# A change to a kernel

A Trainium2 kernel in Tile. Each change is traced through the code before it is run; then its result is given, and at the end why.

## The inputs

From the reference program:

~~~python
D_MODEL = 1024
BATCH = 1
SEQ = 512
DEPTH = 1
HEAD_DIM = 64
FOX_HEADS = 4
FOX_W = FOX_HEADS * HEAD_DIM
CONV_W = 256
CONV_K = 3
MLSTM_HEADS = 4
MLSTM_W = MLSTM_HEADS * HEAD_DIM
MLSTM_CHUNK = 64
SWA_Q_HEADS = 8
SWA_KV_HEADS = 2
SWA_W = SWA_Q_HEADS * HEAD_DIM
SWA_KV_W = SWA_KV_HEADS * HEAD_DIM
WINDOW = 128
Q_BLOCK = 128
REL_BUCKETS = 32
REL_MAX_DIST = 128
N_BRANCH = 4
D_FF = -(-8 * D_MODEL // (3 * 256)) * 256
EPS = 1e-6
SPLIT_SIZES = (FOX_W, FOX_W, FOX_W, FOX_HEADS,
               CONV_W, CONV_W, CONV_W,
               MLSTM_W, MLSTM_W, MLSTM_W, MLSTM_HEADS, MLSTM_HEADS, MLSTM_W,
               SWA_W, SWA_KV_W, SWA_KV_W,
               N_BRANCH * D_MODEL)
IN_COLS = sum(SPLIT_SIZES)
kernel_name = 'hybrid_fox_conv_mlstm_swa_block'
_drawn_inputs = setup_inputs
def setup_inputs(seed: int = 0) -> dict:
    key = jax.random.key(seed)
    ks = jax.random.split(key, 24)
    def nrm(k, shape, scale):
        return jax.random.normal(k, shape, jnp.float32) * scale
    return {
        'x': nrm(ks[0], (BATCH, SEQ, D_MODEL), 1.0),
        'rel_bias': nrm(ks[1], (REL_BUCKETS, SWA_Q_HEADS), 0.5),
        'attn_norm': 1.0 + nrm(ks[2], (DEPTH, D_MODEL), 0.05),
        'w_in': nrm(ks[3], (DEPTH, D_MODEL, IN_COLS), D_MODEL ** -0.5),
        'fox_f_bias': 3.0 + nrm(ks[4], (DEPTH, FOX_HEADS), 1.0),
        'fox_q_gain': 1.0 + nrm(ks[5], (DEPTH, HEAD_DIM), 0.05),
        'fox_k_gain': 1.0 + nrm(ks[6], (DEPTH, HEAD_DIM), 0.05),
        'conv_w': nrm(ks[7], (DEPTH, CONV_K, CONV_W), CONV_K ** -0.5),
        'mlstm_i_bias': nrm(ks[8], (DEPTH, MLSTM_HEADS), 0.1),
        'mlstm_f_bias': 4.0 + nrm(ks[9], (DEPTH, MLSTM_HEADS), 1.0),
        'mlstm_h_gain': 1.0 + nrm(ks[10], (DEPTH, MLSTM_W), 0.05),
        'swa_q_gain': 1.0 + nrm(ks[11], (DEPTH, HEAD_DIM), 0.05),
        'swa_k_gain': 1.0 + nrm(ks[12], (DEPTH, HEAD_DIM), 0.05),
        'swa_sinks': nrm(ks[13], (DEPTH, SWA_Q_HEADS), 1.0),
        'w_fox_out': nrm(ks[14], (DEPTH, FOX_W, D_MODEL), FOX_W ** -0.5),
        'w_conv_out': nrm(ks[15], (DEPTH, CONV_W, D_MODEL), CONV_W ** -0.5),
        'w_mlstm_out': nrm(ks[16], (DEPTH, MLSTM_W, D_MODEL), MLSTM_W ** -0.5),
        'w_swa_out': nrm(ks[17], (DEPTH, SWA_W, D_MODEL), SWA_W ** -0.5),
        'w_merge_out': nrm(ks[18], (DEPTH, D_MODEL, D_MODEL), D_MODEL ** -0.5),
        'ffn_norm': 1.0 + nrm(ks[19], (DEPTH, D_MODEL), 0.05),
        'w_gate': nrm(ks[20], (DEPTH, D_MODEL, D_FF), D_MODEL ** -0.5),
        'w_up': nrm(ks[21], (DEPTH, D_MODEL, D_FF), D_MODEL ** -0.5),
        'w_down': nrm(ks[22], (DEPTH, D_FF, D_MODEL), D_FF ** -0.5),
    }
def setup_inputs(seed=0):
    import zlib
    import numpy as np
    out = dict(_drawn_inputs(seed))
    spreads = {}
    factors = {'fox_q_gain': 7.141,
     'fox_k_gain': 7.031,
     'mlstm_i_bias': 64.0,
     'mlstm_h_gain': 4.112,
     'swa_q_gain': 8.0,
     'swa_k_gain': 8.0,
     'swa_sinks': 200.0,
     'rel_bias': 3.178}
    for name, (base, spread) in spreads.items():
        noise = np.random.default_rng([zlib.crc32(name.encode()), seed]).standard_normal(out[name].shape)
        drawn = base * np.exp(spread * noise) if base else spread * noise
        out[name] = __import__('jax').numpy.asarray(drawn.astype(out[name].dtype))
    for name, factor in factors.items():
        out[name] = (out[name] * factor).astype(out[name].dtype)
    return out
~~~

## The kernel

This version passes the check below. Parts that the changes do not touch are left out, as marked.

~~~python
from contextlib import ExitStack
import concourse.bass as bass
import concourse.tile as tile
from concourse import mybir
from concourse.masks import make_identity
from concourse._compat import with_exitstack
F32 = mybir.dt.float32
F32R = mybir.dt.float32r
BF16 = mybir.dt.bfloat16
AF = mybir.ActivationFunctionType
ALU = mybir.AluOpType
PSUM = bass.MemoryType.PSUM
DRAM = bass.MemoryType.DRAM
P = 128
D = 1024
NT = 512
NB = NT // P
KO = D // P
HD = 64
DFF = 2816
FB = DFF // P
EPS = 1e-6
NEG = -1.0e30
BIG = 3.0e38
LW = 384
FOX_H, ML_H, SWA_H, SWA_KV = 4, 4, 8, 2
NV = 396
MG0, FF0, DN0 = 65, 73, 117
MG_ORDER = (0, 4, 1, 5, 2, 6, 3, 7)
C_AN, C_FN, C_FQ, C_FK, C_SQ, C_SK, C_HG, C_CW, C_GB = 0, 8, 16, 17, 18, 19, 20, 22, 28
N_COL = 29
TUNE = {
    "n_s": 59, "n_wk": 11, "w_raw": 4, "w_buf": 4, "w_ahead": 4, "mm": 4,
    "norm_lag": 18, "fox_p": 6, "fox_t": 4, "fox_v": 6, "swa_p": 10, "swa_t": 3, "swa_v": 5, "swa_d": 0,
    "ml_p": 4, "ml_v": 3, "ml_n": 8, "warm": 7, "xn_0": 3, "xn_p": 3,
}
@with_exitstack
def kernel_body(
    ctx: ExitStack,
    tc: tile.TileContext,
    xT: bass.AP,
    cols: bass.AP,
    sinks: bass.AP,
    rel_bias: bass.AP,
    onehot: bass.AP,
    w_tok: bass.AP,
    w_str: bass.AP,
    outT: bass.AP,
):
    nc = tc.nc
    const = ctx.enter_context(tc.tile_pool(name="const", bufs=1))
    big = ctx.enter_context(tc.tile_pool(name="big", bufs=1))
    psum = ctx.enter_context(tc.tile_pool(name="psum", bufs=1, space=PSUM))
    dram = ctx.enter_context(tc.tile_pool(name="dram", bufs=1, space=DRAM))
    N_S, N_WK = TUNE["n_s"], TUNE["n_wk"]
    W_RAW, W_BUF, W_AHEAD = TUNE["w_raw"], TUNE["w_buf"], TUNE["w_ahead"]
    def s_tile(name, dt=F32):
        return big.tile([P, NT], dt, tag="s", name=name, bufs=N_S)
    def wk(name, dt=F32):
        return big.tile([P, NT], dt, tag="wk", name=name, bufs=N_WK)
    def ps_mm(name):
        return psum.tile([P, NT], F32, tag="mm", name=name, bufs=TUNE["mm"])
    def ps_at(name):
        return psum.tile([P, NT], F32, tag="at", name=name, bufs=8 - TUNE["mm"])
    def small(name, n):
        return big.tile([P, n], F32, tag=f"sm{n}", name=name, bufs=4)
    nc.scalar.preload_act_table_set("natural_log_exp_and_others")
    col = const.tile([P, N_COL], F32, name="col")
    xc, wr = [], []
    for ko in range(KO):
        xc.append(wk(f"xc{ko}"))
        nc.sync.dma_start(xc[ko], xT[ko * P:(ko + 1) * P, :])
        if ko % 2 == 0:
            wr.append(big.tile([P, 2 * NV], F32, tag="wraw", name=f"wnr{ko}", bufs=W_RAW))
            if ko == 0:
                nc.sync.dma_start(col, cols)
                nc.sync.dma_start(wr[0][:, 0:NV], w_tok[0, :, 0:NV])
                nc.sync.dma_start(wr[0][:, NV:], w_tok[0, :, NV:])
            else:
                nc.sync.dma_start(wr[-1], w_tok[ko // 2])
    ident = const.tile([P, P], F32, name="ident")
    make_identity(nc, ident)
    ident_bf = const.tile([P, P], BF16, name="ident_bf")
    nc.gpsimd.tensor_copy(ident_bf, ident)
    ones = const.tile([P, 2], F32, name="ones")
    nc.gpsimd.memset(ones, 1.0)
    ones_r = const.tile([P, P], F32R, name="ones_r")
    nc.gpsimd.memset(ones_r.bitcast(F32), 1.0)
    blk = const.tile([P, P], F32R, name="blk")
# ... lines 90 to 92 left out
    mask_f = const.tile([P, P], F32, name="mask_f")
# ... lines 94 to 98 left out
    mask_bf = const.tile([P, P], BF16, name="mask_bf")
    nc.gpsimd.tensor_copy(mask_bf, mask_f)
    qgain = const.tile([P, 2], F32, name="qgain")
    nc.gpsimd.tensor_scalar(qgain[:, 0:1], col[:, C_FQ:C_FQ + 1], HD ** -0.5, None, op0=ALU.mult)
    nc.gpsimd.tensor_scalar(qgain[:, 1:2], col[:, C_SQ:C_SQ + 1], HD ** -0.5, None, op0=ALU.mult)
    def nc_table(name):
        tc.keep_in_program_order(nc.scalar.preload_act_table_set(name))
    def mm3(out, a, b, start, stop):
        nc.tensor.matmul(out, a[0], b[0], start=start, stop=False)
        nc.tensor.matmul(out, a[0], b[1], start=False, stop=False)
        nc.tensor.matmul(out, a[1], b[0], start=False, stop=stop)
    def split(hi, lo, src):
        nc.scalar.copy(hi, src)
        nc.vector.tensor_tensor(lo, src, hi.bitcast(F32), op=ALU.subtract)
    def scaled_split(hi, lo, src, scale):
        nc.scalar.activation(hi, src, AF.Copy, scale=scale)
        nc.vector.scalar_tensor_tensor(
            lo, src, scale, hi.bitcast(F32), op0=ALU.mult, op1=ALU.subtract)
    def rsqrt(v, out, y0, t):
        nc.scalar.activation(t, v, AF.Ln)
        nc.scalar.activation(y0, t, AF.Exp, scale=-0.5)
        nc.scalar.activation(t, y0, AF.Square)
        nc.vector.scalar_tensor_tensor(t, t, -0.5, v, op0=ALU.mult, op1=ALU.mult)
        nc.vector.scalar_tensor_tensor(out, t, 1.5, y0, op0=ALU.add, op1=ALU.mult)
    order = list(range(MG0)) + [MG0 + d for d in MG_ORDER]
    n_w = len(order)
    stream = {"raw": 0, "split": 0, "raws": [], "ready": []}
    def w_load():
        i = stream["raw"]
        if i < n_w:
            stream["raw"] = i + 1
            raw = big.tile([P, 2 * NT], F32, tag="wraw", name=f"wr{i}", bufs=W_RAW)
            nc.sync.dma_start(raw, w_str[order[i]])
            stream["raws"].append(raw)
    def w_split():
        i = stream["split"]
        if i >= n_w:
            return
        stream["split"] = i + 1
        while stream["raw"] <= min(i + W_RAW - 1, n_w - 1):
            w_load()
        hi = big.tile([P, 2 * NT], F32R, tag="whi", name=f"wh{i}", bufs=W_BUF)
        lo = big.tile([P, 2 * NT], F32R, tag="wlo", name=f"wl{i}", bufs=W_BUF)
        split(hi, lo, stream["raws"][i])
        for h in (slice(0, NT), slice(NT, 2 * NT)):
            stream["ready"].append((hi[:, h], lo[:, h]))
    def w_take():
        while len(stream["ready"]) <= W_AHEAD and stream["split"] < n_w:
            w_split()
        return stream["ready"].pop(0)
    def w_blk(w, j, n=P):
        return w[0][:, j * n:(j + 1) * n], w[1][:, j * n:(j + 1) * n]
    background, deferred = [], []
    pace = {"period": 4, "count": 0}
    def later(steps, fn):
        deferred.append([steps, fn])
    def bg():
        while background:
            try:
                next(background[0])
                return
            except StopIteration:
                background.pop(0)
    def tick():
        for d in deferred:
            d[0] -= 1
        due = [d for d in deferred if d[0] <= 0]
        for d in due:
            deferred.remove(d)
            d[1]()
        pace["count"] += 1
        if pace["count"] >= pace["period"] and not deferred:
            pace["count"] = 0
            bg()
    def flush(keep=0):
        while deferred:
            deferred.pop(0)[1]()
        while len(background) > keep:
            bg()
# ... lines 178 to 180 left out
    for _ in range(TUNE["warm"]):
        nc.tensor.matmul(pw, warm[:, 0:P], warm, start=True, stop=True)
    xg = []
    ssq = wk("ssq")
    ps_n = [ps_at(f"psn{t}") for t in range(NB)]
    for ko in range(KO):
        g = col[:, C_AN + ko:C_AN + ko + 1]
# ... lines 188 to 191 left out
        if ko % 2 == 0:
            wnh = big.tile([P, 2 * NV], F32R, tag="whi", name=f"wnh{ko}", bufs=W_BUF)
            wnl = big.tile([P, 2 * NV], F32R, tag="wlo", name=f"wnl{ko}", bufs=W_BUF)
# ... lines 195 to 199 left out
        for t in range(NB):
            tb = slice(t * P, (t + 1) * P)
            mm3(ps_n[t][:, 0:NV], (xh[:, tb], xl[:, tb]), (wh, wl), ko == 0, ko == KO - 1)
        if ko == 0:
            nc.scalar.activation(ssq, xc[ko], AF.Square)
        else:
            sq = wk(f"xsq{ko}")
            nc.scalar.activation(sq, xc[ko], AF.Square)
# ... lines 208 to 210 left out
    rcol = const.tile([P, NB], F32, name="rcol")
    def norm_rows(ssq, r_out, epsv_out, tag):
        pv = (ps_mm if tag == "a" else ps_at)(f"pv_{tag}")
        h, l = wk(f"sh_{tag}", F32R), wk(f"sl_{tag}", F32R)
        nc.vector.tensor_copy(h, ssq)
        nc.vector.tensor_tensor(l, ssq, h.bitcast(F32), op=ALU.subtract)
        nc.tensor.matmul(pv, ones_r, h, start=True, stop=False)
        nc.tensor.matmul(pv, ones_r, l, start=False, stop=True)
        v = wk(f"v_{tag}")
        nc.vector.tensor_scalar(v, pv, 1.0 / D, EPS, op0=ALU.mult, op1=ALU.add)
        if epsv_out is not None:
            nc.vector.tensor_scalar(epsv_out, v, EPS, None, op0=ALU.mult)
        rsqrt(v, r_out, wk(f"y0_{tag}"), wk(f"t_{tag}"))
# ... lines 224 to 231 left out
    snk = const.tile([P, SWA_H], F32, name="snk")
    nc.sync.dma_start(snk, bass.AP(sinks.tensor, sinks.offset, [[0, P], [1, SWA_H]]))
    rb = const.tile([33, SWA_H], F32, name="rb")
# ... lines 235 to 238 left out
    nsnk = const.tile([P, SWA_H], F32, name="nsnk")
# ... lines 240 to 247 left out
        r1 = rcol[:, t:t + 1]
# ... lines 249 to 255 left out
    d_rows = dram.tile([12, NT], F32, name="d_rows")
    acol = const.tile([P, NB, 4], F32, name="acol")
    negc, negm, gexp = [], [], []
    def bcast_row(name, row, part=P):
        t = s_tile(name)
        nc.scalar.dma_start(t, bass.AP(d_rows.tensor, d_rows.offset + row * NT, [[0, P], [1, NT]]))
        return t
# ... lines 263 to 276 left out
        on = wk("g_on")
# ... lines 278 to 302 left out
    def ml_rows():
        for hh in range(ML_H):
            negm.append(bcast_row(f"negm{hh}", 4 + hh))
        for p in range(2):
            t = s_tile(f"gexp{p}")
            for j in range(2):
                nc.scalar.dma_start(
                    t[j * HD:(j + 1) * HD],
                    bass.AP(d_rows.tensor, d_rows.offset + (8 + 2 * p + j) * NT, [[0, HD], [1, NT]]))
            gexp.append(t)
    d_line = dram.tile([SWA_H, LW], F32, name="d_line")
    biasw = []
    def swa_bias_line():
        pl = ps_at("pl")
        nc.tensor.matmul(pl[0:SWA_H, 0:LW], rb, oh, start=True, stop=True)
        ln = wk("ln")
        nc.vector.tensor_copy(ln[0:SWA_H, 0:LW], pl[0:SWA_H, 0:LW])
        nc.scalar.dma_start(d_line, ln[0:SWA_H, 0:LW])
        yield
    def swa_bias_load():
        for i in range(4):
            t = s_tile(f"bw{i}")
            nc.scalar.dma_start(
                t.rearrange("p (h k) -> p h k", h=2),
                bass.AP(d_line.tensor, d_line.offset + 2 * i * LW,
                        [[1, P], [LW, 2], [1, 256]]))
            biasw.append(t)
    xn = []
    def normed_input(ko):
        t = wk(f"xs{ko}")
        nc.sync.dma_start(t, xT[ko * P:(ko + 1) * P, :])
        nc.gpsimd.tensor_tensor(t, t, rb_, op=ALU.mult)
        h, l = s_tile(f"xnh{ko}", F32R), s_tile(f"xnl{ko}", F32R)
        scaled_split(h, l, t, col[:, C_AN + ko:C_AN + ko + 1])
        xn.append((h, l))
    def proj(name, moving=None):
        ps = ps_mm(name)
        mv = moving or xn
        for ko in range(KO):
            if ko % 4 == 0:
                w = w_take()
            mm3(ps, w_blk(w, ko % 4), mv[ko], ko == 0, ko == KO - 1)
            tick()
        return ps
    def rev(t):
        n = t.shape[-1]
        return bass.AP(t.tensor, t.offset + P - 1, [t.ap[0], [P, n // P], [-1, P]])
    def q_stack(name, src, scale=1.0, falling=False):
        out = []
        for j in range(2):
# ... lines 353 to 364 left out
        return out
    def k_stack(name, src):
        out = []
        for j in range(2):
            own, oth = slice(j * HD, j * HD + HD), slice(HD - j * HD, P - j * HD)
            a, b = s_tile(f"{name}a{j}", F32R), s_tile(f"{name}b{j}", F32R)
            nc.scalar.copy(a[own], src[own])
            nc.vector.tensor_copy(a[oth], a.bitcast(F32)[own])
            nc.vector.tensor_tensor(b[own], src[own], a.bitcast(F32)[own], op=ALU.subtract)
            nc.vector.tensor_copy(b[oth], b.bitcast(F32)[own])
            out.append((a, b))
        return out
    def head_normed(name, ps, gain, eps, then):
        qg, sq = s_tile(f"{name}g"), s_tile(f"{name}s")
        nc.scalar.activation(sq, ps, AF.Square)
        nc.scalar.activation(qg, ps, AF.Copy, scale=gain)
        s2 = sum_split(name, sq)
        later(TUNE["norm_lag"], lambda: head_normed_rest(name, qg, sq, s2, eps, then))
    def sum_split(name, sq):
        h, l = s_tile(f"{name}u", F32R), s_tile(f"{name}w", F32R)
        nc.vector.tensor_copy(h, sq)
        nc.gpsimd.tensor_tensor(l, sq, h.bitcast(F32), op=ALU.subtract)
        return h, l
    def head_sums(pm, s2):
        nc.tensor.matmul(pm, blk, s2[0], start=True, stop=False)
        nc.tensor.matmul(pm, blk, s2[1], start=False, stop=True)
    def head_normed_rest(name, qg, sq, s2, eps, then):
        pm = ps_at(f"{name}m")
        head_sums(pm, s2)
        v, y0 = wk(f"{name}v"), wk(f"{name}y")
        if eps is None:
            nc.vector.tensor_scalar(v, pm, 1.0 / HD, EPS, op0=ALU.mult, op1=ALU.add)
        else:
            nc.vector.scalar_tensor_tensor(v, pm, 1.0 / HD, eps, op0=ALU.mult, op1=ALU.add)
        rsqrt(v, sq, y0, sq)
        nc.gpsimd.tensor_tensor(qg, qg, sq, op=ALU.mult)
        then(qg)
    y = {}
    def pt_split(name, src, n):
        h, l = wk(f"{name}h", F32R), wk(f"{name}l", F32R)
        split(h[:, 0:n], l[:, 0:n], src)
        return h, l
    def staged(items, *stages):
        for i in range(len(items) + max(lag for lag, _ in stages)):
            for lag, fn in reversed(stages):
                if 0 <= i - lag < len(items):
                    fn(*items[i - lag])
            yield
# ... lines 413 to 431 left out
        def transposes(h, b):
            c0, n = b * P, NT - b * P
            pt = ps_at(f"ft{h}_{b}")
            for qt in range(b, NB):
                nc.tensor.transpose(
                    pt[:, (qt - b) * P:(qt - b + 1) * P], prob[h, qt][:, c0:c0 + P], ident)
            trans[h, b] = pt_split(f"fx{h}_{b}", pt[:, 0:n], n)
# ... lines 439 to 458 left out
    def swa_attention():
        ysw = []
        for g in range(SWA_KV):
            t = [big.tile([P, 2, NT], F32R, tag="ysw", name=f"ys{n}{g}", bufs=4) for n in "hl"]
# ... lines 463 to 465 left out
        def keys(b):
            return (0, 1) if b == 0 else ((b - 1) * P, 2)
# ... lines 468 to 504 left out
        def transposes(b, g):
            pp = prob.pop((b, g))
            for kk in range(keys(b)[1]):
                pt = ps_at(f"sx{b}_{g}_{kk}")
                for e in range(4):
                    c0 = (e % 2) * 256 + kk * P
                    nc.tensor.transpose(pt[:, e * P:(e + 1) * P], pp[e // 2][:, c0:c0 + P], ident)
                trans[b, g, kk] = pt_split(f"sy{b}_{g}_{kk}", pt, NT)
        def values(b, g):
            k0, nk = keys(b)
            po = ps_at(f"so{b}_{g}")
            for kk in range(nk):
                vv = vs[k0 // P + kk][:, g * P:(g + 1) * P]
                th = trans.pop((b, g, kk))
                nc.tensor.matmul(po, vv, th[0], start=kk == 0, stop=False)
                nc.tensor.matmul(po, vv, th[1], start=False, stop=kk == nk - 1)
            tmp, ys = wk(f"sv{b}_{g}"), wk(f"sw{b}_{g}")
            nc.scalar.copy(tmp[0:HD], po[HD:P])
            pov, tmv = (t.rearrange("p (i j t) -> p i j t", i=2, j=2) for t in (po, tmp))
            ysv = ys[:, 0:256].rearrange("p (i t) -> p i t", i=2)
            for j in range(2):
                nc.vector.tensor_tensor(ysv[j * HD:(j + 1) * HD], pov[0:HD, :, j, :], tmv[0:HD, :, j, :], op=ALU.add)
            yh, yl = ysw[g]
            ysr = bass.AP(ysv.tensor, ysv.offset + P - 1, [ysv.ap[0], ysv.ap[1], [-1, P]])
            split(yh[:, :, b * P:(b + 1) * P], yl[:, :, b * P:(b + 1) * P], ysr)
        items = [(b, g) for b in range(NB) for g in range(SWA_KV)]
        yield from staged(items, (0, scores), (TUNE["swa_t"], transposes), (TUNE["swa_v"], values))
    def ml_attention(pair):
        weights, outs, hs = {}, {}, {}
        def scores(h, b):
            q2, (ka, kb) = mq[h // 2][h % 2], mk[h // 2][h % 2]
            c0, n = b * P, NT - b * P
            ps = ps_at(f"ms{h}_{b}")
            nc.tensor.matmul(ps[:, 0:n], ka[:, c0:c0 + P], q2[:, c0:NT], start=True, stop=False)
            nc.tensor.matmul(ps[:, 0:n], kb[:, c0:c0 + P], q2[:, c0:NT], start=False, stop=True)
            e = wk(f"me{h}_{b}")
            nc.vector.tensor_scalar(e[:, 0:n], negm[h][:, c0:NT], acol[:, b, h:h + 1], 0.0,
                                    op0=ALU.add, op1=ALU.min)
            nc.scalar.activation(e[:, 0:n], e[:, 0:n], AF.Exp)
            nc.gpsimd.affine_select(
# ... lines 545 to 548 left out
        def values(h, b):
            p = h // 2
            c0, n = b * P, NT - b * P
            if b == 0:
                outs[h] = ps_at(f"mo{h}")
            po, th, vv = outs[h], weights.pop((h, b)), vm[b]
            mm3(po[:, c0:NT], (vv[0][:, h * P:(h + 1) * P], vv[1][:, h * P:(h + 1) * P]),
                (th[0][:, 0:n], th[1][:, 0:n]), b == 0, b == NB - 1)
            if b < NB - 1 or h % 2 == 0:
                return
            pe, po = outs[h - 1], outs[h]
            dn, hh, sq = wk(f"mdn{p}"), wk(f"mh{p}"), wk(f"msq{p}")
            nc.scalar.activation(dn[0:HD], pe[HD:P], AF.Abs)
            nc.scalar.activation(dn[HD:P], po[0:HD], AF.Abs)
            nc.vector.tensor_tensor(dn, dn, gexp[p], op=ALU.max)
            for t in range(NB):
                nc.vector.reciprocal(dn[:, t * P:(t + 1) * P], dn[:, t * P:(t + 1) * P])
            nc.vector.tensor_tensor(hh[0:HD], pe[0:HD], dn[0:HD], op=ALU.mult)
            nc.vector.tensor_tensor(hh[HD:P], po[HD:P], dn[HD:P], op=ALU.mult)
            nc.scalar.activation(sq, hh, AF.Square)
            hs[p] = (dn, hh, sq, sum_split(f"ms{p}", sq))
        def normed(h, b):
            if b < NB - 1 or h % 2 == 0:
                return
            p = h // 2
            dn, hh, sq, s2 = hs[p]
            pm = ps_at(f"mpm{p}")
            head_sums(pm, s2)
            v = wk(f"mv{p}")
            nc.vector.tensor_scalar(v, pm, 1.0 / HD, EPS, op0=ALU.mult, op1=ALU.add)
            rsqrt(v, sq, dn, sq)
            nc.vector.scalar_tensor_tensor(hh, hh, col[:, C_HG + p:C_HG + p + 1], sq, op0=ALU.mult, op1=ALU.mult)
            nc.vector.scalar_tensor_tensor(hh, mo[p], 1.0, hh, op0=ALU.add, op1=ALU.mult)
# ... lines 582 to 589 left out
    for n in (6, 14, 22, 30, 38):
        later(n, lambda: next(gr, None))
    later(40, lambda: next(bl, None))
    for ko in range(KO):
        later(TUNE["xn_0"] + TUNE["xn_p"] * ko, lambda ko=ko: normed_input(ko))
    for p in range(2):
        ps = proj(f"pfk{p}", xg)
        head_normed(f"fk{p}", ps, col[:, C_FK:C_FK + 1], epsv, lambda k, p=p: fk.append(k_stack(f"fk{p}", k)))
        ps = proj(f"pfq{p}", xg)
        head_normed(f"fq{p}", ps, qgain[:, 0:1], epsv, lambda q, p=p: fq.append(q_stack(f"fq{p}", q)))
    for p in range(2):
        ps = proj(f"pcu{p}")
        u = wk(f"cu{p}")
        nc.scalar.copy(u, ps)
        ps = proj(f"pcc{p}")
        z = wk(f"cz{p}")
        nc.vector.tensor_tensor(z, ps, u, op=ALU.mult)
# ... lines 607 to 613 left out
        ps = proj(f"pcb{p}")
        nc.vector.tensor_tensor(u, ps, u, op=ALU.mult)
        yh, yl = s_tile(f"ych{p}", F32R), s_tile(f"ycl{p}", F32R)
        split(yh, yl, u)
        y["conv"].append((yh, yl))
    acc = [None] * KO
    merged = []
    def gated(br, last, period=0, then=None):
        ys = y[br]
        nk = len(ys)
        per = 4 // nk
        w_out = None
        for d in range(KO):
            if d % per == 0:
                w_out = w_take()
            pg = proj(f"g{br}{d}")
            po = ps_mm(f"o{br}{d}")
            for k in range(nk):
                mm3(po, w_blk(w_out, (d % per) * nk + k), ys[k], k == 0, k == nk - 1)
                tick()
            t = wk(f"t{br}{d}")
            nc.scalar.activation(t, pg, AF.Tanh, scale=0.5)
            if acc[d] is None:
                acc[d] = s_tile(f"acc{d}")
                nc.vector.scalar_tensor_tensor(acc[d], t, 1.0, po, op0=ALU.add, op1=ALU.mult)
            else:
                nc.vector.scalar_tensor_tensor(t, t, 1.0, po, op0=ALU.add, op1=ALU.mult)
                nc.gpsimd.tensor_tensor(acc[d], acc[d], t, op=ALU.add)
            if last:
                mh, ml = s_tile(f"mgh{d}", F32R), s_tile(f"mgl{d}", F32R)
                scaled_split(mh, ml, acc[d], 0.5)
                merged.append((mh, ml))
            if d == TUNE["swa_d"] and then is not None:
                pace["period"] = period
                background.append(then())
    gated("conv", False)
    flush()
    swa_bias_load()
    nc_table("natural_log_exp_and_others")
    ps = proj("psk")
    head_normed("sk", ps, col[:, C_SK:C_SK + 1], None, lambda k: sk.extend(k_stack("sk", k)))
    for p in range(4):
        ps = proj(f"psq{p}")
        head_normed(f"sq{p}", ps, qgain[:, 1:2], None, lambda q, p=p: sq_.append(q_stack(f"sq{p}", q, falling=True)))
    gated("fox", False, TUNE["swa_p"], swa_attention)
    wv = [w_take() for _ in range(4)]
    for t in range(NB):
        ps = ps_mm(f"pmv{t}")
        tb = slice(t * P, (t + 1) * P)
        for ko in range(KO):
            w = wv[ko // 2]
            mm3(ps[:, 0:256], (xn[ko][0][:, tb], xn[ko][1][:, tb]), w_blk(w, ko % 2, 256), ko == 0, ko == KO - 1)
            if ko % 2:
                tick()
# ... lines 668 to 670 left out
        nc.gpsimd.memset(vlv[:, :, 1:3, :].bitcast(F32), 0.0)
        src = ps[:, 0:256].rearrange("p (g u d) -> p g u d", g=2, u=2)
        for j in range(2):
            split(vhv[:, :, 3 * j, :], vlv[:, :, 3 * j, :], src[:, :, j, :])
        vm.append((vh, vl))
    ml_rows()
    for p in range(2):
        ps = proj(f"pmk{p}")
        mk.append(k_stack(f"mk{p}", ps))
        ps = proj(f"pmq{p}")
        mq.append(q_stack(f"mq{p}", ps, HD ** -0.5))
        ps = proj(f"pmo{p}")
        t = s_tile(f"mo{p}")
        nc.scalar.activation(t, ps, AF.Tanh, scale=0.5)
        mo.append(t)
        if p == 0:
            flush()
            pace["period"] = TUNE["ml_p"]
        background.append(ml_attention(p))
    gated("swa", False)
    flush()
    gated("mlstm", True)
    ff_raw, ff_op = {}, {}
    def ff_load(f):
        if f >= FB:
            return
        r1 = big.tile([P, 2, NT], F32, tag="wraw", name=f"fr{f}", bufs=W_RAW)
        r2_ = big.tile([P, 2, NT], F32, tag="wraw", name=f"fs{f}", bufs=W_RAW)
        src = w_str[FF0 + 2 * f:FF0 + 2 * f + 2]
        nc.sync.dma_start(r1, src[:, :, 0:NT].rearrange("i p c -> p i c"))
        nc.sync.dma_start(r2_, src[:, :, NT:].rearrange("i p c -> p i c"))
        ff_raw[f] = (r1, r2_)
    def ff_sums(f):
        if f >= FB:
            return
        r1, r2_ = ff_raw[f]
        ta = big.tile([P, 2, NT], F32, tag="ysw", name=f"fta{f}", bufs=4)
        t4 = big.tile([P, 2, NT], F32, tag="ysw", name=f"ftb{f}", bufs=4)
        sub = lambda o, p, q: nc.gpsimd.tensor_tensor(o, p, q, op=ALU.subtract)
        sub(ta[:, 0], r1[:, 1], r1[:, 0])
        sub(ta[:, 1], r2_[:, 1], r1[:, 1])
        sub(r1[:, 1], r2_[:, 1], ta[:, 0])
        sub(t4[:, 0], r2_[:, 0], r1[:, 1])
        ff_raw[f] = (r1, ta, r2_, t4[:, 0:1])
    def ff_split(f, j):
        if f >= FB:
            return
        src = ff_raw[f][j]
        n = src.shape[1]
        hi = big.tile([P, 2, NT], F32R, tag="whi", name=f"fh{f}_{j}", bufs=W_BUF)
        lo = big.tile([P, 2, NT], F32R, tag="wlo", name=f"fl{f}_{j}", bufs=W_BUF)
        split(hi[:, 0:n], lo[:, 0:n], src)
        names = (("b11", "t2"), ("t1", "t3"), ("b21", "b22"), ("t4",))[j]
        for i, nm in enumerate(names):
            ff_op[f, nm] = (hi[:, i], lo[:, i])
    HT = NT // 2
    x2 = [None] * KO
    xg_f = [None] * KO
    left = {n: [None] * 4 for n in ("a11", "a12", "a22", "s1", "s2", "s3", "s4")}
    a11 = [[s_tile(f"a11{n}{i}", F32R) for n in "hl"] for i in range(2)]
    ssq2 = wk("ssq2")
    def left_pair(k):
        lo_, hi_ = xg_f[k], xg_f[k + 4]
        ss = [s_tile(f"ls{k}{i}") for i in range(2)]
        sv = [ss[i // 2][:, (i % 2) * HT:(i % 2) * HT + HT] for i in range(4)]
        t1, t2 = slice(0, HT), slice(HT, NT)
        nc.gpsimd.tensor_tensor(sv[0], lo_[:, t2], hi_[:, t2], op=ALU.add)
        nc.gpsimd.tensor_tensor(sv[1], sv[0], lo_[:, t1], op=ALU.subtract)
        nc.gpsimd.tensor_tensor(sv[2], lo_[:, t1], lo_[:, t2], op=ALU.subtract)
        nc.gpsimd.tensor_tensor(sv[3], hi_[:, t1], sv[1], op=ALU.subtract)
        c = slice((k % 2) * HT, (k % 2) * HT + HT)
        h, l = a11[k // 2]
        split(h[:, c], l[:, c], lo_[:, t1])
        left["a11"][k] = (h[:, c], l[:, c])
        h, l = s_tile(f"a2h{k}", F32R), s_tile(f"a2l{k}", F32R)
        split(h, l, hi_)
        left["a12"][k], left["a22"][k] = (h[:, t1], l[:, t1]), (h[:, t2], l[:, t2])
        for i in range(2):
            h, l = s_tile(f"lh{k}{i}", F32R), s_tile(f"ll{k}{i}", F32R)
            split(h, l, ss[i])
            left[f"s{2 * i + 1}"][k], left[f"s{2 * i + 2}"][k] = (h[:, t1], l[:, t1]), (h[:, t2], l[:, t2])
    for n, d in enumerate(MG_ORDER):
        xr = wk(f"xr{d}")
        nc.scalar.dma_start(xr, xT[d * P:(d + 1) * P, :])
        ps = proj(f"mg{d}", merged)
        t = s_tile(f"x2_{d}")
        nc.vector.tensor_tensor(t, ps, xr, op=ALU.add)
        x2[d] = t
        xg_f[d] = wk(f"xgf{d}")
        nc.scalar.activation(xg_f[d], t, AF.Copy, scale=col[:, C_FN + d:C_FN + d + 1])
        if n == 0:
            nc.scalar.activation(ssq2, t, AF.Square)
        else:
            sq = wk(f"x2sq{d}")
            nc.scalar.activation(sq, t, AF.Square)
            nc.gpsimd.tensor_tensor(ssq2, ssq2, sq, op=ALU.add)
        if n % 2:
            left_pair(d - 4)
        if n == 4:
            ff_load(0)
        if n == 5:
            ff_sums(0)
        if n == 6:
            ff_load(1)
            ff_split(0, 0)
            ff_split(0, 1)
        if n == 7:
            ff_split(0, 2)
            ff_split(0, 3)
    r2 = s_tile("r2")
    def product(ps, w, a, start, stop):
        for k in range(4):
            wb = slice(k * P, (k + 1) * P)
            (wh, wl), (ah, al) = w, left[a][k]
            nc.tensor.matmul(ps, wh[:, wb], ah, start=start and k == 0, stop=False, skip_group_check=True)
            nc.tensor.matmul(ps, wh[:, wb], al, start=False, stop=False, skip_group_check=True)
            nc.tensor.matmul(ps, wl[:, wb], ah, start=False, stop=stop and k == 3, skip_group_check=True)
    HB = FB // 2
    CUT = ((0, 6), (6, 5))
    dn = {"load": 0, "split": 0, "raw": {}, "op": {}}
    dn_list = [(p, d, c) for p in range(2) for d in range(KO) for c in range(2)]
    def dn_load():
        i = dn["load"]
        dn["load"] = i + 1
        p, d, c = dn_list[i]
        at, n = (d * FB + p * HB + CUT[c][0]) * P, CUT[c][1] * P
        raw = big.tile([P, 2 * NT], F32, tag="wraw", name=f"dr{i}", bufs=W_RAW)
        done = 0
        while done < n:
            t, o = divmod(at + done, 2 * NT)
            m = min(n - done, 2 * NT - o)
            nc.sync.dma_start(raw[:, done:done + m], w_str[DN0 + t, :, o:o + m])
            done += m
        dn["raw"][i] = raw
    def dn_split(to):
        while dn["split"] < to:
            i = dn["split"]
            while dn["load"] < min(to + 1, len(dn_list)):
                dn_load()
            dn["split"] = i + 1
            n = CUT[dn_list[i][2]][1] * P
            hi = big.tile([P, 2 * NT], F32R, tag="whi", name=f"dh{i}", bufs=W_BUF)
            lo = big.tile([P, 2 * NT], F32R, tag="wlo", name=f"dl{i}", bufs=W_BUF)
            split(hi[:, 0:n], lo[:, 0:n], dn["raw"].pop(i)[:, 0:n])
            dn["op"][i] = (hi, lo)
    def unit(f, ahead):
        op = lambda n: ff_op.pop((f, n))
        bA, bB, bC = ps_mm(f"fa{f}")[:, 0:HT], ps_at(f"fb{f}")[:, 0:HT], ps_mm(f"fc{f}")[:, 0:HT]
        gt, ut = wk(f"gt{f}"), wk(f"ut{f}")
        t1, t2 = slice(0, HT), slice(HT, NT)
        ahead[0]()
        product(bA, op("b11"), "a11", True, True)
        nc.scalar.copy(gt[:, t2], bA)
        product(bB, op("t2"), "s2", True, True)
        nc.vector.tensor_tensor(ut[:, t1], gt[:, t2], bB, op=ALU.add)
        ahead[1]()
        product(bC, op("t1"), "s1", True, True)
        if f == 0:
            norm_rows(ssq2, r2, None, "f")
        product(bB, op("t3"), "s3", False, True)
        nc.vector.tensor_tensor(ut[:, t2], gt[:, t2], bB, op=ALU.add)
        nc.vector.tensor_tensor(ut[:, t2], ut[:, t2], bC, op=ALU.add)
        ahead[2]()
        product(bA, op("b21"), "a12", False, True)
        product(bB, op("t4"), "a22", False, True)
        nc.vector.tensor_tensor(gt[:, t2], gt[:, t2], bB, op=ALU.add)
        nc.gpsimd.tensor_tensor(gt[:, t2], gt[:, t2], r2[:, t2], op=ALU.mult)
        nc.vector.tensor_tensor(gt[:, t1], bA, r2[:, t1], op=ALU.mult)
        nc.scalar.activation(gt, gt, AF.Silu)
        product(bC, op("b22"), "s4", False, True)
        nc.vector.tensor_tensor(ut[:, t1], ut[:, t1], bC, op=ALU.add)
        ahead[3]()
        nc.gpsimd.tensor_tensor(ut, ut, gt, op=ALU.mult)
        ah, al = s_tile(f"ah{f}", F32R), s_tile(f"al{f}", F32R)
        split(ah, al, ut)
        return ah, al
    def next_unit(f):
        def loads():
            if f + 1 != HB:
                ff_load(f + 1)
            ff_sums(f)
        def rest():
            ff_split(f, 2)
            ff_split(f, 3)
        return loads, lambda: ff_split(f, 0), lambda: ff_split(f, 1), rest
    def next_down(p):
        i = p * 2 * KO
        return (lambda: dn_load()), (lambda: dn_split(i + 1)), (lambda: dn_split(i + 2)), (lambda: None)
    for p in range(2):
        act = []
        for f in range(p * HB, p * HB + HB):
            act.append(unit(f, next_unit(f + 1) if f + 1 < p * HB + HB else next_down(p)))
        for d in range(KO):
            ps = ps_mm(f"dn{p}_{d}")
            for c in range(2):
                i = (p * KO + d) * 2 + c
                dn_split(min(i + 3, (p + 1) * 2 * KO))
                if p == 0 and i == 10:
                    ff_load(HB)
                if p == 0 and i == 12:
                    ff_sums(HB)
                if p == 0 and i == 14:
                    ff_split(HB, 0)
                    ff_load(HB + 1)
                w = dn["op"].pop(i)
                for j in range(CUT[c][1]):
                    f = CUT[c][0] + j
                    mm3(ps, w_blk(w, j), act[f], f == 0, f == HB - 1)
            if p == 0 and d == KO - 1:
                for j in range(1, 4):
                    ff_split(HB, j)
            o = wk(f"o{p}_{d}")
            n = NT // 2 if p and d == KO - 1 else NT
            for c in range(0, NT, n):
                nc.vector.tensor_tensor(o[:, c:c + n], ps[:, c:c + n], r2[:, c:c + n], op=ALU.mult)
                if p == 0:
                    nc.gpsimd.tensor_tensor(x2[d], x2[d], o, op=ALU.add)
                else:
                    nc.vector.tensor_tensor(o[:, c:c + n], o[:, c:c + n], x2[d][:, c:c + n], op=ALU.add)
                    nc.sync.dma_start(outT[d * P:(d + 1) * P, c:c + n], o[:, c:c + n])
_INS = ["xT", "cols", "sinks", "rel_bias", "onehot", "w_tok", "w_str"]
_OUTS = [((D, NT), "float32")]
_TC = {"schedule_with_timeline_sim": True}
def _layout(inputs):
    import numpy as np
    i = {k: np.asarray(v) for k, v in inputs.items()}
    f32 = i["x"].dtype
    w_in = i["w_in"][0]
    sizes = [("fq", 256), ("fk", 256), ("fv", 256), ("ff", 4), ("cu", 256), ("cb", 256), ("cc", 256),
             ("mq", 256), ("mk", 256), ("mv", 256), ("mi", 4), ("mf", 4), ("mo", 256),
             ("sq", 512), ("sk", 128), ("sv", 128), ("g", 4096)]
    part, o = {}, 0
    for n, s in sizes:
        part[n] = w_in[:, o:o + s]
        o += s
    def blocks(w):
        k, m = w.shape
        return w.reshape(k // P, P, m // P, P).transpose(2, 1, 0, 3).reshape(m // P, P, k)
    def out_blocks(w):
        k, m = w.shape
        b = blocks(w)
        n = NT // k
        return b.reshape(m // P // n, n, P, k).transpose(0, 2, 1, 3).reshape(m // P // n, P, NT)
    w_tok = np.concatenate([part["fv"], part["sv"], part["ff"], part["mf"], part["mi"]], axis=1)
    w_tok = w_tok.reshape(KO // 2, 2, P, NV).transpose(0, 2, 1, 3).reshape(KO // 2, P, 2 * NV)
    B = {n: blocks(part[n]) for n in ("fq", "fk", "cu", "cb", "cc", "mq", "mk", "mo", "sq", "sk", "g")}
    seq = []
    def add(*tiles):
        for t in tiles:
            seq.extend(t.reshape(P, -1, NT).transpose(1, 0, 2))
# ... lines 921 to 924 left out
    def gates(br, w):
        ob = out_blocks(w)
        per = NT // w.shape[0]
        for d in range(KO):
            if d % per == 0:
                add(ob[d // per])
            add(B["g"][br * KO + d])
    gates(1, i["w_conv_out"][0])
    add(*B["sk"], *B["sq"])
# ... lines 934 to 940 left out
    wg, wu = blocks(i["w_gate"][0]), blocks(i["w_up"][0])
    for f in range(FB):
        add(wg[f], wu[f])
    add(blocks(i["w_down"][0]).transpose(1, 0, 2).reshape(P, -1))
    w_str = np.stack(seq).reshape(-1, 2, P, NT).transpose(0, 2, 1, 3).reshape(-1, P, 2 * NT)
    cols = np.zeros((P, N_COL), f32)
    cols[:, C_AN:C_AN + KO] = i["attn_norm"][0].reshape(KO, P).T
    cols[:, C_FN:C_FN + KO] = i["ffn_norm"][0].reshape(KO, P).T
    for c, n in ((C_FQ, "fox_q_gain"), (C_FK, "fox_k_gain"), (C_SQ, "swa_q_gain"), (C_SK, "swa_k_gain")):
        cols[:, c] = np.tile(i[n][0], 2)
# ... lines 951 to 961 left out
    for dist in range(P):
        oh[32, 255 - dist] = 0.0
        oh[bucket[dist], 255 - dist] = 1.0
    return {
        "xT": i["x"][0].T, "cols": cols, "sinks": i["swa_sinks"][0], "rel_bias": i["rel_bias"],
        "onehot": oh, "w_tok": w_tok, "w_str": w_str,
    }
def kernel(**inputs):
# ... lines 970 to 974 left out
    laid = _layout(inputs)
    nc = _bacc.Bacc("TRN2", target_bir_lowering=False, num_devices=1)
    arrays, args = {}, []
    for name in _INS:
        a = _np.ascontiguousarray(laid[name])
        arrays[f"in_{name}_dram"] = a
        args.append(nc.dram_tensor(f"in_{name}_dram", a.shape, _mybir.dt.from_np(a.dtype), kind="ExternalInput").ap())
    for i, (shape, dtype) in enumerate(_OUTS):
        dt = _mybir.dt.from_np(_np.dtype(dtype))
        args.append(nc.dram_tensor(f"out_{i}_dram", shape, dt, kind="ExternalOutput").ap())
# ... lines 985 to 987 left out
    got = r.results[0]["out_0_dram"]
    return _np.ascontiguousarray(got.T)[None]
~~~

## The check

Each version is built for the chip and then run in the instruction-level simulator with its race detector on. The run must end, and the outputs must be finite and agree with the reference within bounds. A version can fail by a data race, a semaphore race, a deadlock, NaN or inf, wrong values, a read of memory that it has not written, or a refusal by the build. The simulator fills memory that was never written with NaN and refuses most reads of bytes that still belong to an earlier tile. Tile gives a tile its slot at its first write; tiles of one tag take their slots in the order in which the code first writes them, while other ready work may be reordered; a deadlock over slots is found when the kernel is built.

## Change 1, to the kernel above

~~~diff
--- before.py
+++ after.py
@@ -30,7 +30,7 @@
 C_AN, C_FN, C_FQ, C_FK, C_SQ, C_SK, C_HG, C_CW, C_GB = 0, 8, 16, 17, 18, 19, 20, 22, 28
 N_COL = 29
 TUNE = {
-    "n_s": 59, "n_wk": 11, "w_raw": 4, "w_buf": 4, "w_ahead": 4, "mm": 4,
+    "n_s": 55, "n_wk": 11, "w_raw": 6, "w_buf": 4, "w_ahead": 4, "mm": 4,
     "norm_lag": 18, "fox_p": 6, "fox_t": 4, "fox_v": 6, "swa_p": 10, "swa_t": 3, "swa_v": 5, "swa_d": 0,
     "ml_p": 4, "ml_v": 3, "ml_n": 8, "warm": 7, "xn_0": 3, "xn_p": 3,
 }
@@ -695,23 +695,27 @@
         if f >= FB:
             return
         r1 = big.tile([P, 2, NT], F32, tag="wraw", name=f"fr{f}", bufs=W_RAW)
-        r2_ = big.tile([P, 2, NT], F32, tag="wraw", name=f"fs{f}", bufs=W_RAW)
+        rr = big.tile([P, 2, NT], F32, tag="wraw", name=f"fs{f}", bufs=W_RAW)
+        ta = big.tile([P, 2, NT], F32, tag="ysw", name=f"fta{f}", bufs=4)
         src = w_str[FF0 + 2 * f:FF0 + 2 * f + 2]
-        nc.sync.dma_start(r1, src[:, :, 0:NT].rearrange("i p c -> p i c"))
-        nc.sync.dma_start(r2_, src[:, :, NT:].rearrange("i p c -> p i c"))
-        ff_raw[f] = (r1, r2_)
-    def ff_sums(f):
+        nc.sync.dma_start(ta, src[:, :, 0:NT].rearrange("i p c -> p i c"))
+        nc.sync.dma_start(r1[:, 0], src[0, :, 0:NT])
+        nc.sync.dma_start(rr, src[:, :, NT:].rearrange("i p c -> p i c"))
+        nc.gpsimd.dma_start(ta, src[1].rearrange("p (i c) -> p i c", i=2), accum_op=ALU.add)
+        ff_raw[f] = [r1, ta, rr]
+    def ff_t2(f):
         if f >= FB:
             return
-        r1, r2_ = ff_raw[f]
-        ta = big.tile([P, 2, NT], F32, tag="ysw", name=f"fta{f}", bufs=4)
-        t4 = big.tile([P, 2, NT], F32, tag="ysw", name=f"ftb{f}", bufs=4)
-        sub = lambda o, p, q: nc.gpsimd.tensor_tensor(o, p, q, op=ALU.subtract)
-        sub(ta[:, 0], r1[:, 1], r1[:, 0])
-        sub(ta[:, 1], r2_[:, 1], r1[:, 1])
-        sub(r1[:, 1], r2_[:, 1], ta[:, 0])
-        sub(t4[:, 0], r2_[:, 0], r1[:, 1])
-        ff_raw[f] = (r1, ta, r2_, t4[:, 0:1])
+        r1, ta, _ = ff_raw[f]
+        nc.scalar.copy(r1[:, 1], ta[:, 0])
+        nc.gpsimd.dma_start(r1[:, 1], w_str[FF0 + 2 * f + 1, :, NT:], accum_op=ALU.add)
+    def ff_t4(f):
+        if f >= FB:
+            return
+        t4 = wk(f"ftb{f}")
+        nc.scalar.copy(t4, ff_raw[f][0][:, 1])
+        nc.gpsimd.dma_start(t4, w_str[FF0 + 2 * f, :, NT:], accum_op=ALU.add)
+        ff_raw[f].append(t4.rearrange("p (i c) -> p i c", i=1))
     def ff_split(f, j):
         if f >= FB:
             return
@@ -734,10 +738,11 @@
         ss = [s_tile(f"ls{k}{i}") for i in range(2)]
         sv = [ss[i // 2][:, (i % 2) * HT:(i % 2) * HT + HT] for i in range(4)]
         t1, t2 = slice(0, HT), slice(HT, NT)
-        nc.gpsimd.tensor_tensor(sv[0], lo_[:, t2], hi_[:, t2], op=ALU.add)
-        nc.gpsimd.tensor_tensor(sv[1], sv[0], lo_[:, t1], op=ALU.subtract)
-        nc.gpsimd.tensor_tensor(sv[2], lo_[:, t1], lo_[:, t2], op=ALU.subtract)
-        nc.gpsimd.tensor_tensor(sv[3], hi_[:, t1], sv[1], op=ALU.subtract)
+        eng = nc.vector if k == 3 else nc.gpsimd
+        eng.tensor_tensor(sv[0], lo_[:, t2], hi_[:, t2], op=ALU.subtract)
+        eng.tensor_tensor(sv[1], sv[0], lo_[:, t1], op=ALU.subtract)
+        eng.tensor_tensor(sv[2], lo_[:, t1], lo_[:, t2], op=ALU.subtract)
+        eng.tensor_tensor(sv[3], hi_[:, t1], sv[1], op=ALU.add)
         c = slice((k % 2) * HT, (k % 2) * HT + HT)
         h, l = a11[k // 2]
         split(h[:, c], l[:, c], lo_[:, t1])
@@ -749,32 +754,45 @@
             h, l = s_tile(f"lh{k}{i}", F32R), s_tile(f"ll{k}{i}", F32R)
             split(h, l, ss[i])
             left[f"s{2 * i + 1}"][k], left[f"s{2 * i + 2}"][k] = (h[:, t1], l[:, t1]), (h[:, t2], l[:, t2])
+    xr = {}
+    def x_load(n):
+        if n < KO:
+            d = MG_ORDER[n]
+            xr[d] = wk(f"xr{d}")
+            nc.sync.dma_start(xr[d], xT[d * P:(d + 1) * P, :])
+    x_load(0)
+    x_load(1)
     for n, d in enumerate(MG_ORDER):
-        xr = wk(f"xr{d}")
-        nc.scalar.dma_start(xr, xT[d * P:(d + 1) * P, :])
+        x_load(n + 2)
         ps = proj(f"mg{d}", merged)
         t = s_tile(f"x2_{d}")
-        nc.vector.tensor_tensor(t, ps, xr, op=ALU.add)
+        nc.vector.tensor_tensor(t, ps, xr.pop(d), op=ALU.add)
         x2[d] = t
-        xg_f[d] = wk(f"xgf{d}")
+        xg_f[d] = s_tile(f"xgf{d}")
         nc.scalar.activation(xg_f[d], t, AF.Copy, scale=col[:, C_FN + d:C_FN + d + 1])
+        if n % 2:
+            left_pair(d - 4)
         if n == 0:
             nc.scalar.activation(ssq2, t, AF.Square)
         else:
             sq = wk(f"x2sq{d}")
             nc.scalar.activation(sq, t, AF.Square)
             nc.gpsimd.tensor_tensor(ssq2, ssq2, sq, op=ALU.add)
-        if n % 2:
-            left_pair(d - 4)
+        if n == 1:
+            ff_load(0)
+        if n == 3:
+            ff_t2(0)
+            ff_load(1)
         if n == 4:
-            ff_load(0)
+            ff_t4(0)
         if n == 5:
-            ff_sums(0)
+            ff_t2(1)
         if n == 6:
-            ff_load(1)
+            ff_load(2)
             ff_split(0, 0)
             ff_split(0, 1)
         if n == 7:
+            ff_t4(1)
             ff_split(0, 2)
             ff_split(0, 3)
     r2 = s_tile("r2")
@@ -785,15 +803,14 @@
             nc.tensor.matmul(ps, wh[:, wb], ah, start=start and k == 0, stop=False, skip_group_check=True)
             nc.tensor.matmul(ps, wh[:, wb], al, start=False, stop=False, skip_group_check=True)
             nc.tensor.matmul(ps, wl[:, wb], ah, start=False, stop=stop and k == 3, skip_group_check=True)
-    HB = FB // 2
-    CUT = ((0, 6), (6, 5))
+    PARTS = ((0, 8), (8, 7), (15, 7))
     dn = {"load": 0, "split": 0, "raw": {}, "op": {}}
-    dn_list = [(p, d, c) for p in range(2) for d in range(KO) for c in range(2)]
+    dn_list = [(p, d) for p in range(3) for d in range(KO)]
     def dn_load():
         i = dn["load"]
         dn["load"] = i + 1
-        p, d, c = dn_list[i]
-        at, n = (d * FB + p * HB + CUT[c][0]) * P, CUT[c][1] * P
+        p, d = dn_list[i]
+        at, n = (d * FB + PARTS[p][0]) * P, PARTS[p][1] * P
         raw = big.tile([P, 2 * NT], F32, tag="wraw", name=f"dr{i}", bufs=W_RAW)
         done = 0
         while done < n:
@@ -808,7 +825,7 @@
             while dn["load"] < min(to + 1, len(dn_list)):
                 dn_load()
             dn["split"] = i + 1
-            n = CUT[dn_list[i][2]][1] * P
+            n = PARTS[dn_list[i][0]][1] * P
             hi = big.tile([P, 2 * NT], F32R, tag="whi", name=f"dh{i}", bufs=W_BUF)
             lo = big.tile([P, 2 * NT], F32R, tag="wlo", name=f"dl{i}", bufs=W_BUF)
             split(hi[:, 0:n], lo[:, 0:n], dn["raw"].pop(i)[:, 0:n])
@@ -816,11 +833,15 @@
     def unit(f, ahead):
         op = lambda n: ff_op.pop((f, n))
         bA, bB, bC = ps_mm(f"fa{f}")[:, 0:HT], ps_at(f"fb{f}")[:, 0:HT], ps_mm(f"fc{f}")[:, 0:HT]
+        bD = ps_at("fd0")[:, 0:HT] if f == 0 else bB
         gt, ut = wk(f"gt{f}"), wk(f"ut{f}")
         t1, t2 = slice(0, HT), slice(HT, NT)
         ahead[0]()
         product(bA, op("b11"), "a11", True, True)
         nc.scalar.copy(gt[:, t2], bA)
+        if f == 0:
+            product(bA, op("b21"), "a12", False, True)
+            product(bD, op("t4"), "a22", True, True)
         product(bB, op("t2"), "s2", True, True)
         nc.vector.tensor_tensor(ut[:, t1], gt[:, t2], bB, op=ALU.add)
         ahead[1]()
@@ -829,61 +850,60 @@
             norm_rows(ssq2, r2, None, "f")
         product(bB, op("t3"), "s3", False, True)
         nc.vector.tensor_tensor(ut[:, t2], gt[:, t2], bB, op=ALU.add)
-        nc.vector.tensor_tensor(ut[:, t2], ut[:, t2], bC, op=ALU.add)
+        if f == 0:
+            nc.vector.tensor_tensor(gt[:, t2], ut[:, t2], bD, op=ALU.add)
+        nc.vector.tensor_tensor(ut[:, t2], bC, ut[:, t2], op=ALU.subtract)
         ahead[2]()
-        product(bA, op("b21"), "a12", False, True)
-        product(bB, op("t4"), "a22", False, True)
-        nc.vector.tensor_tensor(gt[:, t2], gt[:, t2], bB, op=ALU.add)
+        if f:
+            product(bA, op("b21"), "a12", False, True)
+            product(bB, op("t4"), "a22", False, True)
+            nc.vector.tensor_tensor(gt[:, t2], gt[:, t2], bB, op=ALU.add)
         nc.gpsimd.tensor_tensor(gt[:, t2], gt[:, t2], r2[:, t2], op=ALU.mult)
         nc.vector.tensor_tensor(gt[:, t1], bA, r2[:, t1], op=ALU.mult)
         nc.scalar.activation(gt, gt, AF.Silu)
         product(bC, op("b22"), "s4", False, True)
-        nc.vector.tensor_tensor(ut[:, t1], ut[:, t1], bC, op=ALU.add)
+        nc.vector.tensor_tensor(ut[:, t1], bC, ut[:, t1], op=ALU.subtract)
         ahead[3]()
         nc.gpsimd.tensor_tensor(ut, ut, gt, op=ALU.mult)
         ah, al = s_tile(f"ah{f}", F32R), s_tile(f"al{f}", F32R)
         split(ah, al, ut)
         return ah, al
     def next_unit(f):
-        def loads():
-            if f + 1 != HB:
-                ff_load(f + 1)
-            ff_sums(f)
-        def rest():
+        def last():
             ff_split(f, 2)
             ff_split(f, 3)
-        return loads, lambda: ff_split(f, 0), lambda: ff_split(f, 1), rest
+            ff_t4(f + 1)
+        return (lambda: ff_load(f + 2)), (lambda: ff_split(f, 0)), (lambda: (ff_split(f, 1), ff_t2(f + 1))), last
     def next_down(p):
-        i = p * 2 * KO
-        return (lambda: dn_load()), (lambda: dn_split(i + 1)), (lambda: dn_split(i + 2)), (lambda: None)
-    for p in range(2):
+        def last():
+            pass
+        return (lambda: dn_load()), (lambda: dn_split(p * KO + 1)), (lambda: dn_split(p * KO + 2)), last
+    for p, (f0, nf) in enumerate(PARTS):
         act = []
-        for f in range(p * HB, p * HB + HB):
-            act.append(unit(f, next_unit(f + 1) if f + 1 < p * HB + HB else next_down(p)))
+        for f in range(f0, f0 + nf):
+            act.append(unit(f, next_unit(f + 1) if f + 1 < f0 + nf else next_down(p)))
         for d in range(KO):
             ps = ps_mm(f"dn{p}_{d}")
-            for c in range(2):
-                i = (p * KO + d) * 2 + c
-                dn_split(min(i + 3, (p + 1) * 2 * KO))
-                if p == 0 and i == 10:
-                    ff_load(HB)
-                if p == 0 and i == 12:
-                    ff_sums(HB)
-                if p == 0 and i == 14:
-                    ff_split(HB, 0)
-                    ff_load(HB + 1)
-                w = dn["op"].pop(i)
-                for j in range(CUT[c][1]):
-                    f = CUT[c][0] + j
-                    mm3(ps, w_blk(w, j), act[f], f == 0, f == HB - 1)
-            if p == 0 and d == KO - 1:
+            i = p * KO + d
+            dn_split(min(i + 3, (p + 1) * KO))
+            if p < 2:
+                if d == 1:
+                    ff_load(f0 + nf + 2)
+                if d == 3:
+                    ff_t4(f0 + nf + 1)
+                if d == 6:
+                    ff_split(f0 + nf, 0)
+            w = dn["op"].pop(i)
+            for j in range(nf):
+                mm3(ps, w_blk(w, j), act[j], j == 0, j == nf - 1)
+            if p < 2 and d == KO - 1:
                 for j in range(1, 4):
-                    ff_split(HB, j)
+                    ff_split(f0 + nf, j)
             o = wk(f"o{p}_{d}")
-            n = NT // 2 if p and d == KO - 1 else NT
+            n = NT // 2 if p == 2 and d == KO - 1 else NT
             for c in range(0, NT, n):
                 nc.vector.tensor_tensor(o[:, c:c + n], ps[:, c:c + n], r2[:, c:c + n], op=ALU.mult)
-                if p == 0:
+                if p < 2:
                     nc.gpsimd.tensor_tensor(x2[d], x2[d], o, op=ALU.add)
                 else:
                     nc.vector.tensor_tensor(o[:, c:c + n], o[:, c:c + n], x2[d][:, c:c + n], op=ALU.add)
~~~

### Trace

1. The hunks, in the diff's order.
   - `TUNE`: tag "s" goes from 59 to 55 slots (2 KiB each) and "wraw" from 4 to 6 (4 KiB each).
   - `ff_load`: fills `ta` (tag "ysw"), `r1[:, 0]` and `rr` by DMA, then accumulates into `ta` from gpsimd.
   - `ff_sums` becomes `ff_t2` (writes `r1[:, 1]`) and `ff_t4` (writes `ftb`, tag "wk").
   - `left_pair`: signs change, and k == 3 runs on VectorE.
   - Merge loop: `xr` is loaded ahead, `xgf` moves to tag "s", and the ff calls move.
   - `PARTS` gives three parts (8, 7, 7) with 24 down tiles.
   - `unit`: new bank `fd0`, moved products, reversed subtractions.
   - `next_unit`, `next_down` and the down loop: new load, t2, t4 and split schedule.

2. Space. "s" loses 4 x 2 KiB and "wraw" gains 2 x 4 KiB, so the sum does not change. `ta` remains in "ysw" at 4 KiB, and `ftb` uses an existing "wk" slot.

3. Do the new signs still give the product? `_layout` has `add(wg[f], wu[f])`, so the two tiles of f hold gate (b11, b21) and up (b12, b22).
   - `ta` becomes (b11+b12, b12+b22), t2 = b11+b12+b22, and t4 = t2+b21.
   - The left side is s1 = a21-a22, s2 = s1-a11, s3 = a11-a21, s4 = a12+s2.
   - This is the old scheme with A's second column, B's second row and the up column negated. t1, t4 and s4 are stored with reversed sign.
   - Up rows come out as `bC - ut`, which the two reversed subtractions do. The gate rows keep a12*b21 and U3 + a22*t4. The algebra agrees.

4. Unit 0. `bA` is copied into `gt[:, t2]`, then receives b21 with start False. `bD` starts its own bank. The first `gt[:, t2]` value, P1, is read by both `ut` additions before `gt[:, t2] = ut + bD` replaces it. Tag "at" holds fd0, fb0 and pv_f, three of four banks. This closes.

5. Is an accumulating DMA legal here? It is issued by `nc.gpsimd.dma_start(..., accum_op=ALU.add)`. The Trainium skill's DMA page ties accumulate to the GpSimd queue and warns that the earlier DMA's semaphore must be waited for. Destination overlap makes Tile put that wait between `dma_start(ta, ...)` and the accumulate. Shapes are [128, 2, 512] on both sides. The copies before the other two accumulates are tracked likewise.

6. Tag "s". Merge, n = 5 inside `left_pair`: merged 16, x2 6, xgf 2, a11 4, earlier pairs 12, ls 2, new 6, total 48. In part 0: left operands 28, x2 8, r2 1, act 16, total 53 of 55. The attention phase uses fewer slots than before, but `q_stack`, `gate_rows` and `fox_attention` are partly left out, so its peak cannot be formed.

7. Tag "wraw", six slots.
   - n = 1: raws 69..72 and f0's two, 6. n = 3: 71, 72, f0, f1, 6. n = 6: f0, f1, f2, 6.
   - Unit 0 loads f3 beside f1 and f2, 6.
   - Part 0 down, d = 1: f8 and f9 hold 4. `dn_split(4)` leaves dr4, and `ff_load(10)` asks for two, total 7.
   Is this a deadlock? `rr` of f10 waits for a slot. The split of dr4 needs only dr4's DMA, issued earlier, and a whi/wlo slot that d = 0's matmuls free. It does not depend on `rr`, so it can go ahead. The wait costs time only.

8. Tags "ysw" and "wk". `ta` lives from load to `ff_split(f, 1)`: three at most of four slots. In the merge loop "wk" holds at most three xr, ssq2, a square and two ftb, and not all at once, so fewer than 7 of 11. Unit 0 holds gt, ut, ftb1, ssq2 and five of `norm_rows`, 9.

9. Who writes `r1[:, 1]` for each f? `ff_load` writes only `r1[:, 0]`. The only writers of the other half are the two lines of `ff_t2`. Its calls:
   - the merge loop calls `ff_t2(0)` at n = 3 and `ff_t2(1)` at n = 5;
   - `next_unit(f)` calls `ff_t2(f + 1)`. Part 0's units 0..6 pass 1..7, giving t2 for 2..8;
   - unit 7 gets `next_down(0)`, whose four callables are `dn_load`, `dn_split(1)`, `dn_split(2)` and `last`, which is `pass`;
   - the down loop calls `ff_load`, `ff_t4` and `ff_split`, and no `ff_t2`;
   - part 1's units 8..13 pass 9..14, giving t2 for 10..15.
   So f = 9 has no t2. The same count leaves out f = 16 after part 1, while part 2 passes 16..21 and so covers 17..21 (22 returns at once).

10. Is f = 9 read all the same? Loads cover it: unit 6 runs `next_unit(7)`, which calls `ff_load(9)`. In part 0's down loop at d == 3, `ff_t4(f0 + nf + 1)` is `ff_t4(9)`. It executes `nc.scalar.copy(t4, ff_raw[9][0][:, 1])`, reading 512 floats per partition of `fr9` that nothing wrote under that name. Unit 8 would read them again through `next_unit(9)` and `ff_split(9, 0)`, as operand t2.

11. What is in those bytes? By f = 9 all six "wraw" slots have held weight tiles whose 4 KiB rows were written. The second 2 KiB of `fr9` therefore still belongs to an earlier tile, and the simulator refuses such a read. For f = 8 the chain is complete: unit 6 calls `ff_t2(8)` and then `ff_t4(8)`, so the fault begins exactly at `ff_t4(9)`.

12. Remaining places. `x_load` writes each xr before its `pop`, with three live. `left_pair` on VectorE reads SBUF tiles at one start partition. `act[j]` is indexed from 0 in each part, with `nf` matching `PARTS`. The last output is split only when p == 2. Down row offsets `(d * FB + PARTS[p][0]) * P` cover 8 + 7 + 7 = 22 blocks.

13. Weighing. The seventh "wraw" request is a possible stall that step 7 resolves. The missing `ff_t2(9)` is certain on every schedule, since no instruction writes `r1[:, 1]` of f = 9 before `ff_t4(9)` copies it. The forecast is a refused read of stale bytes at that copy. Were it let through, wrong values would follow from units 9 and 16.

Verdict before the run: it reads memory that it has not written, or goes out of bounds (chance of passing: 3 in 100).

### Result

The version deadlocked.

~~~text
DeadlockException: Deadlock detected!
Tile fta12_6140 (needed by I-6141, InstDMACopy from kernel.py::701) is waiting for a slot of tag 'ysw' of pool 'big' (bufs=4); all of that tag's slots are held by fta10_5756, fta11_6009, fta8_5338, fta9_5469.
Tile dr5_5789 (needed by I-5790, InstDMACopy from kernel.py::819) is waiting for a slot of tag 'wraw' of pool 'big' (bufs=6); all of that tag's slots are held by fr10_5754, fr8_5336, fr9_5467, fs10_5755, fs8_5337, fs9_5468.
If the tiles on a line above must be live at the same time, raise bufs= for their tag or give some of them another tag.
  line 1005, in kernel: with _tile.TileContext(nc, **_TC) as tc:
~~~

## Trying a fix

On the line for dr5, the six holders are the r1 and rr tiles of f = 8, 9, 10. In part 0's down loop f8 and f9 hold four "wraw" slots. At d == 1 the changed line `ff_load(f0 + nf + 2)` puts fr10 and fs10 ahead of dr5, so once dr4 is split nothing is left. Slot fr8 is freed by `ff_split(8, 0)` at d == 6, whose whi tile is first written after that of dr5: a cycle, which step 7 dismissed after looking only at dr4. On the other line, fta12 waits behind it, since fta8 goes only at d == 7. Part 1 repeats this with f = 15, 16, 17. The repair must load the third unit after the first split. Steps 9 to 11 rightly found the missing `ff_t2(9)`; it and `ff_t2(16)` need a call too.

~~~diff
--- before.py
+++ after.py
@@ -889,9 +889,10 @@
             if p < 2:
                 if d == 1:
-                    ff_load(f0 + nf + 2)
+                    ff_t2(f0 + nf + 1)
                 if d == 3:
                     ff_t4(f0 + nf + 1)
                 if d == 6:
                     ff_split(f0 + nf, 0)
+                    ff_load(f0 + nf + 2)
             w = dn["op"].pop(i)
             for j in range(nf):
~~~

Two slots now stay with the down tiles up to d = 5, where dr7 and dr8 fill six. After the split at d == 6 frees fr8, fr10 and fs10 fit beside dr8. In unit 8, fs11 waits only for `ff_split(9, 0)`, whose input is complete. "ysw" peaks at three tiles, and t2 exists for f = 9 and 16 before `ff_t4`. The remaining risk is a fault in the accumulating DMAs or values that the build-time deadlock hid; it looks modest. Chance of passing: 84 in 100.

The patched version passed the check.

The pass confirms that the moved load breaks the cycle and that no slot fault lay behind it; the patched version was not run on a chip. It cures the fault and gives up prefetching units 10 and 17 from d == 1. No run tested the two added `ff_t2` calls alone. The forecast's '"ysw" peaks at three tiles' holds only in code order: the build that deadlocked had four held at once, and the patch leaves `ff_load` writing `ta` in the same way. The sentence 'The repair must load the third unit after the first split' is too strict. By the printed code, the load could also stand at d == 5 behind `dn_split`: dr8 is then already loaded, and no other down tile is asked for before the split at d == 6. That placement was not run.

## Why change 1 failed

The deciding rule is the check's: tiles of one tag are first written in code order, so no later down tile can pass an ff tile that the code writes first. Before the change, `ff_load(HB + 1)` came at i == 14, after `ff_split(HB, 0)`, when the part's remaining down tiles were already loaded.

On a chip. The build stops while the instructions are being ordered, so no program exists and nothing reaches a chip.

The trace in hindsight. Step 7 counted seven requests but stopped at dr4, which can indeed be split, and closed with "The wait costs time only". It never asked for the next down tile.

Step 8's "three at most of four slots" for "ysw" holds only in code order. `ff_load` writes `ta` by a DMA that needs no "wraw" slot, so a later unit's `ta` took the fourth slot while nothing had freed the first.

Steps 9 to 11 found a second fault that the printed code supports. The build stopped before any read, so its effect was never run; the patched version calls `ff_t2(f0 + nf + 1)` at d == 1 and lacks it. Step 13 ranked that fault first, although a slot deadlock is found at build time, ahead of any simulated read. Its clause that step 7 resolves the stall repeats step 7's error.

Step 6's "The attention phase uses fewer slots than before" is not supported either: no hunk changes what that phase allocates, and it only has 55 slots of tag "s" to draw on instead of 59. This did not decide the result.

To carry over. When a change prefetches another group of tiles into a tag that a streaming loop also uses, count the slots at every later trip until the group's first release, and check whether that release must write a second tag behind the very stream it is blocking.
